# A change to a kernel

A Trainium2 kernel in Tile for eight cores. Each change is traced through the code before it is run; then its result is given, and at the end why.

## The reference

~~~python
import jax, jax.numpy as jnp
from jax import lax
import numpy as np
D_MODEL = 1024
BATCH = 1
SEQ = 1024
DEPTH = 1
D_MIX = D_MODEL
D_CONV = D_MIX // 2
D_RET = D_MIX - D_CONV
N_RET_HEADS = 4
RET_HEAD_DIM = D_RET // N_RET_HEADS
CONV_WIDTH = 31
CHUNK = 128
D_FF = ((8 * D_MODEL // 3 + 255) // 256) * 256
D_PLE = 256
ROPE_BASE = 10000.0
EPS = 1e-6
D_IN = 2 * D_CONV + 4 * D_RET
kernel_name = "hymba_conformer_retention_block"
def rmsnorm(x, w):
    xf = x.astype(jnp.float32)
    y = xf * lax.rsqrt(jnp.mean(xf * xf, axis=-1, keepdims=True) + EPS)
    return (y * w.astype(jnp.float32)).astype(x.dtype)
def layernorm(x, w, b):
    xf = x.astype(jnp.float32)
    mu = jnp.mean(xf, axis=-1, keepdims=True)
    var = jnp.mean(jnp.square(xf - mu), axis=-1, keepdims=True)
    y = (xf - mu) * lax.rsqrt(var + EPS)
    return (y * w.astype(jnp.float32) + b.astype(jnp.float32)).astype(x.dtype)
def rotary(t, pos):
    half = t.shape[-1] // 2
    freqs = ROPE_BASE ** (-jnp.arange(half, dtype=jnp.float32) / half)
    ang = pos[:, None] * freqs[None, :]
    cos = jnp.cos(ang)[None, :, None, :]
    sin = jnp.sin(ang)[None, :, None, :]
    t1, t2 = t[..., :half], t[..., half:]
    return jnp.concatenate([t1 * cos - t2 * sin, t1 * sin + t2 * cos], axis=-1)
def conformer_conv(u_a, u_b, dw_w, dw_b, ln_w, ln_b):
    u = u_a * jax.nn.sigmoid(u_b)
    y = lax.conv_general_dilated(
        u, dw_w[:, None, :].astype(u.dtype), window_strides=(1,),
        padding=[(CONV_WIDTH - 1, 0)],
        dimension_numbers=("NWC", "WIO", "NWC"),
        feature_group_count=D_CONV)
    y = y + dw_b
    y = layernorm(y, ln_w, ln_b)
    return jax.nn.silu(y)
def chunkwise_retention(q, k, v):
    b, s, h, dh = q.shape
    nc = s // CHUNK
    log_g = jnp.log(1.0 - 2.0 ** (-5.0 - jnp.arange(h, dtype=jnp.float32)))
    idx = jnp.arange(CHUNK, dtype=jnp.float32)
    rel = idx[:, None] - idx[None, :]
    decay_in = jnp.where(rel >= 0, jnp.exp(log_g[:, None, None] * jnp.maximum(rel, 0.0)), 0.0)
    q_decay = jnp.exp(log_g[:, None] * (idx + 1.0))[None, :, :, None]
    k_decay = jnp.exp(log_g[:, None] * (CHUNK - 1.0 - idx))[None, :, :, None]
    chunk_decay = jnp.exp(log_g * CHUNK)[None, :, None, None]
    def to_chunks(t):
        return t.reshape(b, nc, CHUNK, h, dh).transpose(1, 0, 3, 2, 4)
    def step(state, qkv):
        qc, kc, vc = qkv
        scores = jnp.einsum("bhid,bhjd->bhij", qc, kc) * decay_in[None]
        inner = jnp.einsum("bhij,bhjd->bhid", scores, vc)
        cross = jnp.einsum("bhid,bhde->bhie", qc, state) * q_decay
        new_state = state * chunk_decay + jnp.einsum("bhjd,bhje->bhde", kc * k_decay, vc)
        return new_state, inner + cross
    state0 = jnp.zeros((b, h, dh, dh), jnp.float32)
    _, out = lax.scan(step, state0, (to_chunks(q), to_chunks(k), to_chunks(v)))
    return out.transpose(1, 0, 3, 2, 4).reshape(b, s, h, dh)
def retention_group(hq, hk, hv, hg):
    b, s, _ = hq.shape
    shp = (b, s, N_RET_HEADS, RET_HEAD_DIM)
    pos = jnp.arange(s, dtype=jnp.float32)
    q = rotary(hq.reshape(shp).astype(jnp.float32), pos)
    k = rotary(hk.reshape(shp).astype(jnp.float32), pos) * (RET_HEAD_DIM ** -0.5)
    v = hv.reshape(shp).astype(jnp.float32)
    o = chunkwise_retention(q, k, v)
    o = o * lax.rsqrt(jnp.mean(o * o, axis=-1, keepdims=True) + EPS)
    o = o.reshape(b, s, D_RET).astype(hg.dtype)
    return jax.nn.silu(hg) * o
def setup_float32(seed: int = 0) -> dict:
    key = jax.random.key(0)
    ks = jax.random.split(key, 20)
    f32 = jnp.float32
    def nrm(k, shape, scale):
        return jax.random.normal(k, shape, f32) * scale
    def gain(k, shape):
        return 1.0 + 0.01 * jax.random.normal(k, shape, f32)
    L = DEPTH
    return {
        "x": nrm(ks[0], (BATCH, SEQ, D_MODEL), 1.0),
        "p": nrm(ks[1], (DEPTH, BATCH, SEQ, D_PLE), 1.0),
        "mix_pre_norm": gain(ks[2], (L, D_MODEL)),
        "w_in": nrm(ks[3], (L, D_MODEL, D_IN), D_MODEL ** -0.5),
        "conv_dw_w": nrm(ks[4], (L, CONV_WIDTH, D_CONV), CONV_WIDTH ** -0.5),
        "conv_dw_b": nrm(ks[5], (L, D_CONV), 0.01),
        "conv_ln_w": gain(ks[6], (L, D_CONV)),
        "conv_ln_b": nrm(ks[7], (L, D_CONV), 0.01),
        "w_out": nrm(ks[8], (L, D_MIX, D_MODEL), D_MIX ** -0.5),
        "mix_post_norm": gain(ks[9], (L, D_MODEL)),
        "ffn_pre_norm": gain(ks[10], (L, D_MODEL)),
        "w_ffn_gate": nrm(ks[11], (L, D_MODEL, D_FF), D_MODEL ** -0.5),
        "w_ffn_up": nrm(ks[12], (L, D_MODEL, D_FF), D_MODEL ** -0.5),
        "w_ffn_down": nrm(ks[13], (L, D_FF, D_MODEL), D_FF ** -0.5),
        "ffn_post_norm": gain(ks[14], (L, D_MODEL)),
        "w_ple_gate": nrm(ks[15], (L, D_MODEL, D_MODEL), D_MODEL ** -0.5),
        "w_ple_proj": nrm(ks[16], (L, D_PLE, D_MODEL), D_PLE ** -0.5),
        "ple_post_norm": gain(ks[17], (L, D_MODEL)),
    }
def reference_float32(x, p, mix_pre_norm, w_in, conv_dw_w, conv_dw_b, conv_ln_w, conv_ln_b,
              w_out, mix_post_norm, ffn_pre_norm, w_ffn_gate, w_ffn_up, w_ffn_down,
              ffn_post_norm, w_ple_gate, w_ple_proj, ple_post_norm):
    for i in range(DEPTH):
        h = rmsnorm(x, mix_pre_norm[i])
        u = h @ w_in[i]
        c0, c1 = D_CONV, 2 * D_CONV
        u_a, u_b = u[..., :c0], u[..., c0:c1]
        hq = u[..., c1:c1 + D_RET]
        hk = u[..., c1 + D_RET:c1 + 2 * D_RET]
        hv = u[..., c1 + 2 * D_RET:c1 + 3 * D_RET]
        hg = u[..., c1 + 3 * D_RET:]
        y_conv = conformer_conv(u_a, u_b, conv_dw_w[i], conv_dw_b[i], conv_ln_w[i], conv_ln_b[i])
        y_ret = retention_group(hq, hk, hv, hg)
        y = jnp.concatenate([y_conv, y_ret], axis=-1) @ w_out[i]
        x = x + rmsnorm(y, mix_post_norm[i])
        h = rmsnorm(x, ffn_pre_norm[i])
        f = (jax.nn.silu(h @ w_ffn_gate[i]) * (h @ w_ffn_up[i])) @ w_ffn_down[i]
        x = x + rmsnorm(f, ffn_post_norm[i])
        e = jax.nn.sigmoid(x @ w_ple_gate[i]) * (p[i].astype(x.dtype) @ w_ple_proj[i])
        x = x + rmsnorm(e, ple_post_norm[i])
    return x
_drawn_inputs = setup_float32
def setup_float32(seed=0):
    import zlib
    import numpy as np
    out = dict(_drawn_inputs(seed))
    spreads = {}
    factors = {'mix_pre_norm': 12.188,
     'conv_dw_b': 15.701,
     'conv_ln_w': 36.962,
     'conv_ln_b': 38.432,
     'mix_post_norm': 32.619,
     'ffn_pre_norm': 39.768,
     'ffn_post_norm': 175.449,
     'ple_post_norm': 200.0}
    for name, (base, spread) in spreads.items():
        noise = np.random.default_rng([zlib.crc32(name.encode()), seed]).standard_normal(out[name].shape)
        drawn = base * np.exp(spread * noise) if base else spread * noise
        out[name] = __import__('jax').numpy.asarray(drawn.astype(out[name].dtype))
    for name, factor in factors.items():
        out[name] = (out[name] * factor).astype(out[name].dtype)
    return out
def setup_inputs():
    return {k: jnp.asarray(v).astype(jnp.bfloat16) for k, v in setup_float32(0).items()}
def reference(**inputs):
    out = reference_float32(**{k: v.astype(jnp.float32) for k, v in inputs.items()})
    return jax.tree.map(lambda v: v.astype(jnp.bfloat16), out)
~~~

## The kernel

This version passes the check below.

~~~python
import contextlib
import numpy as np
import ml_dtypes
from concourse import bass, mybir
from concourse.replica_groups import get_cc_xor_peer_info
F32 = mybir.dt.float32
BF16 = mybir.dt.bfloat16
F16 = mybir.dt.float16
ACT = mybir.ActivationFunctionType
OP = mybir.AluOpType
EPS = 1e-6
GROUPS = [list(range(8))]
def input_shard_spec():
    heads = ("core_a", "core_b")
    return {"conv_dw_w": (None, None, heads), "conv_dw_b": (None, heads)}
def _tables():
    half = 64
    pos = np.arange(1024, dtype=np.float32)
    freqs = (10000.0 ** (-np.arange(half, dtype=np.float32) / half)).astype(np.float32)
    ang = pos[:, None] * freqs[None, :]
    cs = np.concatenate([np.cos(ang), np.sin(ang)], axis=1).astype(np.float32)
    cs = cs.reshape(2, 4, 128, 128).transpose(0, 2, 1, 3).astype(np.float16)
    tbl = np.zeros((8, 128, 10), np.float32)
    i = np.arange(512, dtype=np.float64).reshape(4, 128).T
    for core in range(8):
        h, hf = core // 2, core % 2
        g = 1.0 - 2.0 ** (-5.0 - h)
        tbl[core, :, 0:4] = g ** (-(i + 1.0)) * 128.0 ** -0.5
        tbl[core, :, 4:8] = EPS * g ** (-2.0 * (i + 1.0))
        tbl[core, :, 8] = hf * g ** 512.0
        tbl[core, :, 9] = hf
    ident = np.eye(128, dtype=np.float32)
    mask = np.triu(np.ones((128, 128), np.float32))
    return cs, tbl, ident, mask
def kernel(tc, ins, outs):
    nc = tc.nc
    cs_np, tbl_np, ident_np, mask_np = _tables()
    cs_d = nc.inline_tensor(cs_np, name="cs_tab")
    tbl_d = nc.inline_tensor(tbl_np, name="core_tab")
    im_d = nc.inline_tensor(np.concatenate(
        [ident_np.astype(ml_dtypes.bfloat16), mask_np.astype(ml_dtypes.bfloat16),
         ident_np.astype(np.float16).view(ml_dtypes.bfloat16)], axis=1), name="im_tab")
    pid = nc.sync.partition_id()
    half = nc.sync.snap(pid % 2)
    head = nc.sync.snap(pid // 2)
    gpid = nc.gpsimd.partition_id()
    gslot = nc.gpsimd.snap((gpid // 2) * 2)
    with tc.sbuf_pool(name="persist", bufs=1) as P, tc.sbuf_pool(name="stat", bufs=4) as ST, \
            tc.psum_pool(name="ps", bufs=2) as PS, tc.psum_pool(name="pacc", bufs=1) as PA:
        _body(tc, nc, ins, outs[0], P, ST, PS, PA, cs_d, tbl_d, im_d, pid, half, head, gslot)
def _body(tc, nc, ins, out, P, ST, PS, PA, cs_d, tbl_d, im_d, pid, half, head, gslot):
    ENG = mybir.EngineType
    sync_dep = mybir.DependencyInfo(mybir.DependencyClass.Sync, mybir.DependencyReason.DATA)
    t = {}
    t["stream"] = []
    def wload(o, i):
        stream = t["stream"]
        d = nc.sync.dma_start(out=o, in_=i)
        if len(stream) >= 4:
            tc.add_manual_dep(d.ins, stream[-4].ins.name, sync_dep, reason="bounded prefetch")
        stream.append(d)
    order = {ENG.PE, ENG.Activation, ENG.DVE, ENG.Pool}
    with tc.manual_schedule(engines=order):
        _phases(tc, nc, ins, P, ST, PS, PA, cs_d, tbl_d, im_d, pid, half, head, gslot, wload, t)
    allx, x4 = t["allx"], t["x4"]
    sets = [range(1, 3), range(4, 7), range(3, 8, 4)]
    kind = {r: i for i, q in enumerate(sets) for r in q}
    with tc.collective(replica_groups=GROUPS, shared_outs=[a[:] for a in allx], sems=6) as cc:
        for arm in tc.SwitchCoreId([ENG.Pool, ENG.SP, ENG.Activation]):
            rank = arm.logical % 8
            peer = get_cc_xor_peer_info(arm.logical, rank, node_id_4=arm.node_id_4)
            if rank != 0:
                for n in range(2):
                    cc.remote_dma(allx[n][:, rank, :], x4[n][:], remote_sem=cc.sems[3 * n + kind[rank]],
                                  pid=peer.peer_pid, routing_id=peer.peer_routing_id, dma_engine_mask=peer.peer_dma_mask)
            else:
                cc.wait_entry_barrier(synchronizes=[])
                masks = [get_cc_xor_peer_info(arm.logical + r, r, node_id_4=arm.node_id_4).peer_dma_mask for r in range(8)]
                count = [bin(q).count("1") for q in masks]
                for n in range(2):
                    for f, ranks in enumerate(sets):
                        cc.wait_inc(cc.sems[3 * n + f], sum(count[r] for r in ranks),
                                    acquire=[allx[n][:, ranks.start:ranks.stop:ranks.step, :]])
                out_v = out[0].rearrange("(p r) d -> p r d", r=8)
                pieces = [(None, n) for n in range(2)] + [(q, n) for n in range(2) for q in sets]
                for i, (q, n) in enumerate(pieces):
                    q = q or range(0, 1)
                    src = x4[n][:].unsqueeze(1) if q[0] == 0 else allx[n][:, q.start:q.stop:q.step, :]
                    eng = nc.sync if i % 2 == 0 else nc.scalar
                    eng.dma_start(out=out_v[:, q.start:q.stop:q.step, 512 * n:512 * n + 512], in_=src)
    t["pools"].close()
def _phases(tc, nc, ins, P, ST, PS, PA, cs_d, tbl_d, im_d, pid, half, head, gslot, wload, t):
    x, p = ins["x"], ins["p"]
    ds = bass.ds
    mm = nc.tensor.matmul
    V, A, G, T = nc.vector, nc.scalar, nc.gpsimd, nc.tensor
    im = P.tile([128, 384], BF16, name="im")
    ident = im[:, 0:128]
    mask = im[:, 128:256]
    ident16 = im[:, 256:384].bitcast(F16)
    tbl = P.tile([128, 10], F32, name="tbl")
    vecs_r = P.tile([64, 128], BF16, name="vecs_r")
    vecs = P.tile([128, 64], F32, name="vecs")
    expo = P.tile([128, 8], F32, name="expo")
    warm = P.tile([128, 1], F32, name="warm")
    wz = P.tile([128, 512], BF16, name="wz")
    ones_r = P.tile([1, 128], BF16, name="ones_r")
    bcr = P.tile([3, 1024], BF16, name="bcr")
    bc = P.tile([128, 3, 1024], BF16, name="bc")
    w_out = [P.tile([128, 8, 512], BF16, name=f"w_out{n}") for n in range(2)]
    w_g = P.tile([128, 8, 2816], BF16, name="w_g")
    w_u = P.tile([128, 8, 2816], BF16, name="w_u")
    w_pp = P.tile([128, 2, 1024], BF16, name="w_pp")
    xo = P.tile([128, 1024], BF16, name="xo")
    po = P.tile([128, 256], BF16, name="po")
    rc = [P.tile([128, 8, 32], F16, name=f"rc{i}") for i in range(2)]
    rr = P.tile([128, 8, 64], F16, name="rr")
    s_in = P.tile([128, 128], BF16, name="s_in")
    pproj = P.tile([128, 1024], F32, name="pproj")
    yT = P.tile([128, 4, 128], F16, name="yT")
    pT2 = P.tile([128, 2, 128], BF16, name="pT2")
    identf = P.tile([128, 128], F32, name="identf")
    ones_f = P.tile([128, 128], F32, name="ones_f")
    pj = [PA.tile([128, 512], F32, name=f"acc{n}") for n in range(2)]
    def keep_warm(n, ps):
        for _ in range(n):
            mm(ps[:], lhsT=wz[:, 0:128], rhs=wz[:], start=True, stop=True)
    def hs(n):
        return slice(512 * n, 512 * n + 512)
    def bcast_mm(i, n, tag):
        ps = PS.tile([128, 512], F32, name=tag)
        mm(ps[:], lhsT=ident[0:i + 1, i:i + 1].broadcast_to([i + 1, 128]), rhs=bcr[0:i + 1, hs(n)], start=True, stop=True)
        return ps
    def bcast(i, n, tag):
        ps = bcast_mm(i, n, tag)
        A.copy(bc[:, i, hs(n)], ps[:])
    with tc.sbuf_pool(name="ph1", bufs=1) as Q, tc.sbuf_pool(name="ph1r", bufs=2) as QR, \
            tc.collective(replica_groups=GROUPS, shared_outs=[rc[0][:], rc[1][:], s_in[:], rr[:], w_out[0][:], w_out[1][:]], sems=6) as cc:
        xs = Q.tile([128, 4, 1024], BF16, name="xs")
        xh = Q.tile([32, 1024], BF16, name="xh")
        w_in = Q.tile([128, 8, 6, 128], BF16, name="w_in")
        cs16 = Q.tile([128, 4, 128], F16, name="cs16")
        cs = Q.tile([128, 4, 128], F32, name="cs")
        G.memset(expo[:], -0.5)
        wpp_v = ins["w_ple_proj"][0].rearrange("(k p) c -> p k c", p=128)
        A.dma_start(out=im[:], in_=im_d[:, :])
        A.dma_start(out=w_pp[:, 0, :], in_=wpp_v[:, 0, :])
        A.dma_start(out=vecs_r[0:8, :], in_=ins["mix_pre_norm"][0, :].rearrange("(k p) -> k p", p=128))
        A.dma_start(out=vecs_r[25:56, :], in_=ins["conv_dw_w"][0, :, :])
        A.dma_start(out=vecs_r[24:25, :], in_=ins["conv_dw_b"][:, :])
        G.dma_start(out=vecs_r[8:16, :], in_=ins["ffn_pre_norm"][0, :].rearrange("(k p) -> k p", p=128))
        G.dma_start(out=vecs_r[16:20, :], in_=ins["conv_ln_w"][0, :].rearrange("(k p) -> k p", p=128))
        G.dma_start(out=vecs_r[20:24, :], in_=ins["conv_ln_b"][0, :].rearrange("(k p) -> k p", p=128))
        G.dma_start(out=bcr[0:1, :], in_=ins["mix_post_norm"][0:1, :])
        for c in range(4):
            nc.sync.dma_start(out=xs[:, c, :], in_=x[0, ds(half * 512 + c * 128, 128), :])
        w_in_v = ins["w_in"][0].rearrange("(k p) (s c) -> p k s c", p=128, c=512)
        SLOT = {"b": 0, "a": 1, "k": 2, "v": 3, "q": 4, "g": 5}
        for nm, s in (("b", 1), ("a", 0), ("k", 3), ("v", 4), ("q", 2), ("g", 5)):
            nc.sync.dma_start(out=w_in[:, :, SLOT[nm], :], in_=w_in_v[:, :, s, ds(head * 128, 128)])
            if nm == "b":
                nc.sync.dma_start(out=xh[:], in_=x[0, ds(half * 480, 32), :])
            if nm == "a":
                nc.sync.dma_start(out=tbl[:], in_=tbl_d[ds(pid, 1), :, :].rearrange("o p c -> (o p) c"))
            if nm == "v":
                nc.sync.dma_start(out=cs16[:], in_=cs_d[ds(half, 1), :, :, :].rearrange("o p c f -> (o p) c f"))
        nc.sync.dma_start(out=po[:], in_=p[0, 0].rearrange("(q r) d -> q r d", r=8)[:, ds(pid, 1), :].rearrange("q o d -> q (o d)"))
        nc.sync.dma_start(out=xo[:], in_=x[0].rearrange("(q r) d -> q r d", r=8)[:, ds(pid, 1), :].rearrange("q o d -> q (o d)"))
        wo_v = ins["w_out"][0].rearrange("(k p) c -> p k c", p=128)
        wload(w_pp[:, 1, :], wpp_v[:, 1, :])
        for n in range(2):
            wload(w_out[n][:, ds(half * 4, 4), :], wo_v[:, ds(half * 4, 4), hs(n)])
        wg_v = ins["w_ffn_gate"][0].rearrange("(k p) c -> p k c", p=128)
        wu_v = ins["w_ffn_up"][0].rearrange("(k p) c -> p k c", p=128)
        for j in range(0, 2816, 512):
            e = min(j + 512, 2816)
            kn = 1024 // (e - j)
            for w, v in ((w_g, wg_v), (w_u, wu_v)):
                for k in range(0, 8, kn):
                    wload(w[:, k:k + kn, j:e], v[:, k:k + kn, j:e])
        V.memset(wz[:], 0.0)
        A.activation(warm[:], expo[:, 0:1], ACT.Silu)
        G.memset(ones_r[:], 1.0)
        G.memset(ones_f[:], 1.0)
        sst = Q.tile([128, 5], F32, name="sst")
        rs = Q.tile([128, 5], F32, name="rs")
        G.memset(sst[:], 1.0)
        on16 = Q.tile([128, 128], F16, name="on16")
        onesb = Q.tile([128, 128], BF16, name="onesb")
        epst = Q.tile([64, 1], F32, name="epst")
        G.memset(on16[:], 1.0 / 512)
        G.memset(onesb[:], 1.0)
        G.memset(epst[:], EPS)
        G.tensor_copy(identf[:], ident)
        for i, nm in enumerate(("ffn_post_norm", "ple_post_norm")):
            G.dma_start(out=bcr[i + 1:i + 2, :], in_=ins[nm][0:1, :])
        keep_warm(7, pj[0])
        xT = Q.tile([128, 8, 544], BF16, name="xT")
        w16 = w_in[:].rearrange("p k s c -> p (k s c)").bitcast(F16).rearrange("p (k s c) -> p k s c", s=6, c=128)
        vb = Q.tile([128, 8], BF16, name="vb")
        rsb = Q.tile([128, 2, 4], BF16, name="rsb")
        dgr = Q.tile([128, 2, 4, 128], BF16, name="dgr")
        dgh = Q.tile([32, 32], F32, name="dgh")
        v05 = Q.tile([128, 31], F32, name="v05")
        def transp_in(src, n, off):
            tp = PS.tile([128, 8, 128], BF16, name="tp")
            for k in range(8):
                T.transpose(tp[:, k, 0:n], src[:, k * 128:(k + 1) * 128], ident[0:n, 0:n])
            V.tensor_copy(xT[:, :, off:off + n], tp[:, :, 0:n])
        def sumsq(c, src, n):
            junk = QR.tile([128, 1024], BF16, name="junk1")
            A.activation(junk[0:n, :], src, ACT.Square, scale=1.0 / 32, accum_out=sst[0:n, c:c + 1])
        def rs_pow(lo, hi):
            G.tensor_scalar(rs[:, lo:hi], sst[:, lo:hi], EPS, None, op0=OP.add)
            G.tensor_tensor(rs[:, lo:hi], rs[:, lo:hi], expo[:, lo:hi], op=OP.pow)
        def scale_w(nm, k0, k1):
            V.tensor_tensor(w16[:, k0:k1, SLOT[nm], :], w_in[:, k0:k1, SLOT[nm], :],
                            vb[:, k0:k1].unsqueeze(2).broadcast_to([128, k1 - k0, 128]), op=OP.mult)
        def scale_w_act(nm, lo, hi):
            for k in range(lo, hi):
                A.activation(w16[:, k, SLOT[nm], :], w_in[:, k, SLOT[nm], :], ACT.Copy, scale=vecs[:, k:k + 1])
        def scale_w_pool(nm, lo, hi):
            for k in range(lo, hi):
                G.tensor_scalar(w16[:, k, SLOT[nm], :], w_in[:, k, SLOT[nm], :], vecs[:, k:k + 1], 1.0, op0=OP.mult, op1=OP.mult)
        transp_in(xs[:, 0, :], 128, 32)
        sumsq(0, xs[:, 0, :], 128)
        transp_in(xs[:, 1, :], 128, 160)
        sumsq(1, xs[:, 1, :], 128)
        transp_in(xs[:, 2, :], 128, 288)
        sumsq(2, xs[:, 2, :], 128)
        vps = PS.tile([128, 64], BF16, name="B")
        T.transpose(vps[:, 0:56], vecs_r[0:56, :], ident[0:56, 0:56])
        V.tensor_copy(vb[:], vps[:, 0:8])
        V.tensor_copy(vecs[:, 0:56], vps[:, 0:56])
        V.tensor_scalar(v05[:], vps[:, 25:56], 0.5, None, op0=OP.mult)
        transp_in(xs[:, 3, :], 128, 416)
        sumsq(3, xs[:, 3, :], 128)
        NP = 24
        diag = Q.tile([128, NP, 128], BF16, name="diag")
        def diags(lo, hi):
            for j in range(lo, hi):
                G.tensor_scalar(diag[:, j, :], ident, vecs[:, 25 + j:26 + j], 0.5, op0=OP.mult, op1=OP.mult)
        diags(0, 3)
        scale_w("b", 0, 2)
        scale_w_act("b", 4, 8)
        scale_w("b", 2, 4)
        transp_in(xh[:], 32, 0)
        rs_pow(0, 4)
        diags(3, 4)
        scale_w("a", 0, 4)
        scale_w("a", 4, 8)
        sumsq(4, xh[:], 32)
        rs_pow(4, 5)
        V.tensor_copy(rsb[:, 0, :], rs[:, 0:4])
        V.tensor_tensor(rsb[:, 1, :], rs[:, 0:4], rsb[:, 0, :], op=OP.subtract)
        for i in range(2):
            V.tensor_tensor(dgr[:, i, :, :], ident.unsqueeze(1).broadcast_to([128, 4, 128]),
                            rsb[:, i, :].unsqueeze(2).broadcast_to([128, 4, 128]), op=OP.mult)
        V.tensor_scalar(dgh[:], identf[0:32, 0:32], rs[0:32, 4:5], tbl[0:32, 9:10], op0=OP.mult, op1=OP.mult)
        u = Q.tile([128, 544], F16, name="u")
        th = Q.tile([128, 544], F32, name="th")
        bb = Q.tile([128, 544], F32, name="bb")
        aa = Q.tile([128, 544], F32, name="aa")
        rb = Q.tile([128, 544], F32, name="rb")
        psb, psa = pj
        for ps, s in ((psb, 0), (psa, 1)):
            for k in range(8):
                mm(ps[:], lhsT=w16[:, k, s, :], rhs=xT[:, k, 32:544], start=(k == 0), stop=(k == 7))
        rps = PS.tile([128, 512], F32, name="B")
        for i in range(2):
            mm(rps[:], lhsT=onesb[:], rhs=dgr[:, i, :, :].rearrange("p c f -> p (c f)"), start=(i == 0), stop=(i == 1))
        psh = PS.tile([128, 64], F32, name="B")
        for s in range(2):
            for k in range(8):
                mm(psh[:, 32 * s:32 * s + 32], lhsT=w16[:, k, s, :], rhs=xT[:, k, 0:32], start=(k == 0), stop=(k == 7))
        rph = PS.tile([128, 32], F32, name="tp")
        mm(rph[:], lhsT=ones_f[0:32, :], rhs=dgh[:], start=True, stop=True)
        scale_w_act("k", 0, 8)
        scale_w("v", 0, 4)
        scale_w("v", 4, 8)
        V.tensor_tensor(cs[:], cs16[:], rs[:, 0:4].unsqueeze(2).broadcast_to([128, 4, 128]), op=OP.mult)
        A.copy(rb[:, 32:544], rps[:])
        A.copy(rb[:, 0:32], rph[:])
        V.tensor_tensor(bb[:, 32:544], psb[:], rb[:, 32:544], op=OP.mult)
        V.tensor_tensor(bb[:, 0:32], psh[:, 0:32], rb[:, 0:32], op=OP.mult)
        A.activation(th[:], bb[:], ACT.Tanh, scale=0.5)
        V.tensor_tensor(aa[:, 32:544], psa[:], rb[:, 32:544], op=OP.mult)
        V.tensor_tensor(aa[:, 0:32], psh[:, 32:64], rb[:, 0:32], op=OP.mult)
        V.scalar_tensor_tensor(u[:], th[:], 1.0, aa[:], op0=OP.add, op1=OP.mult)
        vr = Q.tile([128, 4], F32, name="vr")
        V.tensor_tensor(vr[:], rs[:, 0:4], tbl[:, 0:4], op=OP.mult)
        diags(4, 14)
        scale_w_pool("q", 4, 8)
        diags(14, NP)
        scale_w_act("q", 0, 4)
        scale_w_act("g", 0, 4)
        k_rot = Q.tile([128, 4, 128], F16, name="k_rot")
        q_rot = Q.tile([128, 4, 128], F16, name="q_rot")
        v_sc = Q.tile([128, 4, 128], BF16, name="v_sc")
        sg = Q.tile([128, 4, 128], F32, name="sg")
        kT = Q.tile([128, 4, 128], F16, name="kT")
        qT = Q.tile([128, 4, 128], F16, name="qT")
        pT = Q.tile([128, 4, 128], BF16, name="pT")
        s_bf = Q.tile([128, 4, 128], BF16, name="s_bf")
        s0 = Q.tile([128, 128], BF16, name="s0")
        sso = Q.tile([128, 4], F32, name="sso")
        yr = Q.tile([128, 8, 64], F16, name="yr")
        rrv = rr[:].rearrange("p (g h) f -> p g (h f)", h=2)
        def proj2(c, slot):
            ps = PS.tile([128, 2, 2, 128], F32, name="A")
            for i in range(2):
                proj_half(ps, i, c, slot)
            return ps
        def proj_half(ps, i, c, slot):
            for k in range(8):
                mm(ps[:, i, :, :].rearrange("p a f -> p (a f)"), lhsT=xT[:, k, 32 + (c + i) * 128:160 + (c + i) * 128],
                   rhs=w16[:, k, slot:slot + 2, :].rearrange("p s c -> p (s c)"), start=(k == 0), stop=(k == 7))
        def rotary(ps, c, dst):
            src = ps[:, :, 0, :].rearrange("p b (h f) -> p b h f", f=64)
            a = QR.tile([128, 2, 2, 64], F32, name="rot_a")
            b = QR.tile([128, 2, 2, 64], F32, name="rot_b")
            V.tensor_tensor(a[:], src, cs[:, c:c + 2, 0:64].unsqueeze(2).broadcast_to([128, 2, 2, 64]), op=OP.mult)
            V.tensor_tensor(b[:], src, cs[:, c:c + 2, 64:128].unsqueeze(2).broadcast_to([128, 2, 2, 64]), op=OP.mult)
            V.tensor_tensor(dst[:, c:c + 2, 0:64], a[:, :, 0, :], b[:, :, 1, :], op=OP.subtract)
            V.tensor_tensor(dst[:, c:c + 2, 64:128], a[:, :, 1, :], b[:, :, 0, :], op=OP.add)
        def transp2(src, dst, c):
            tp = PS.tile([128, 2, 128], F16, name="tp")
            for i in range(2):
                T.transpose(tp[:, i, :], src[:, c + i, :], ident16)
            A.copy(dst[:, c:c + 2, :], tp[:])
        def v_scale(ps, c):
            for i in range(2):
                A.activation(v_sc[:, c + i, :], ps[:, i, 1, :], ACT.Copy, scale=vr[:, c + i:c + i + 1])
        def silus(ps, c):
            for i in range(2):
                A.activation(sg[:, c + i, :], ps[:, i, 1, :], ACT.Silu, scale=rs[:, c + i:c + i + 1])
        def scores(c):
            sc = PS.tile([128, 2, 128], F32, name="B")
            for i in range(2):
                mm(sc[:, i, :], lhsT=kT[:, c + i, :], rhs=qT[:, c + i, :], start=True, stop=True)
            V.tensor_tensor(pT[:, c:c + 2, :], sc[:], mask.unsqueeze(1).broadcast_to([128, 2, 128]), op=OP.mult)
        def o_mm(c):
            o_ps = PS.tile([128, 2, 128], F32, name="A")
            for i in range(2):
                mm(o_ps[:, i, :], lhsT=pT[:, c + i, :], rhs=v_sc[:, c + i, :], start=True, stop=False)
                if c + i > 0:
                    mm(o_ps[:, i, :], lhsT=qT[:, c + i, :], rhs=s_bf[:, c + i - 1, :], start=False, stop=False)
                mm(o_ps[:, i, :], lhsT=qT[:, c + i, :], rhs=s0[:], start=False, stop=True)
            return o_ps
        def o_stat(o_ps, c):
            for i in range(2):
                junk = QR.tile([128, 128], BF16, name="junk2")
                A.activation(junk[:], o_ps[:, i, :], ACT.Square, scale=128.0 ** -0.5, accum_out=sso[:, c + i:c + i + 1])
            G.tensor_tensor(sso[:, c:c + 2], sso[:, c:c + 2], tbl[:, 4 + c:6 + c], op=OP.add)
            G.tensor_tensor(sso[:, c:c + 2], sso[:, c:c + 2], expo[:, 0:2], op=OP.pow)
        def o_out(o_ps, c):
            on = QR.tile([128, 2, 128], F16, name="on")
            for i in range(2):
                V.scalar_tensor_tensor(on[:, i, :], o_ps[:, i, :], sso[:, c + i:c + i + 1], sg[:, c + i, :], op0=OP.mult, op1=OP.mult)
            return on
        def o_transp(on, c):
            tp = PS.tile([128, 2, 128], F16, name="tp")
            for i in range(2):
                T.transpose(tp[:, i, :], on[:, i, :], ident16)
            A.copy(yr[:, :, 16 * c:16 * c + 32], tp[:].rearrange("p i (q s) -> p s (i q)", s=8))
        NG, NV = 0, 31 - NP
        accs = [Q.tile([128, 256], F32, name=f"acc_dve{i}") for i in range(2)]
        ycs = [Q.tile([128, 8, 32], F16, name=f"yc{i}") for i in range(2)]
        cps = [PA.tile([128, 256], F32, name=f"acc{i}") for i in range(2)]
        def uv(j, h):
            return u[:, 2 + j + 256 * h:258 + j + 256 * h]
        def taps(h, lo, hi):
            for j in range(lo, hi):
                mm(cps[h][:], lhsT=diag[:, j, :], rhs=uv(j, h), start=(j == 0), stop=(j == NP - 1))
        def etaps(eng, lo, hi, h):
            for j in range(lo, hi):
                if j == NP:
                    eng.tensor_scalar(accs[h][:], uv(j, h), v05[:, j:j + 1], vecs[:, 24:25], op0=OP.mult, op1=OP.add)
                else:
                    eng.scalar_tensor_tensor(accs[h][:], uv(j, h), v05[:, j:j + 1], accs[h][:], op0=OP.mult, op1=OP.add)
        def vtaps(lo, hi):
            for j in range(NP + NG + lo, NP + NG + hi):
                for h in range(2):
                    etaps(V, j, j + 1, h)
        def conv_send(h):
            V.tensor_tensor(ycs[h][:], cps[h][:].rearrange("p (f s) -> p s f", s=8), accs[h][:].rearrange("p (f s) -> p s f", s=8), op=OP.add)
            cc.remote_dma_broadcast_einops(rc[h][:], ycs[h][:], remote_sem=cc.sems[h], rearrange="R p S f -> S p R f")
            cc.wait_inc(cc.sems[h], 16, acquire=[rc[h][:]])
        for j in range(NP, NP + NG):
            for h in range(2):
                etaps(G, j, j + 1, h)
        ln = [{}, {}]
        def ln_a(h):
            r = ln[h]
            r["v"] = rc[h][:].rearrange("p (g h) f -> p g (h f)", h=2)
            gram = PS.tile([64, 66], F32, name="B")
            r["mu"] = PS.tile([128, 1, 64], F32, name="A")
            for g in range(4):
                mm(gram[:, 64:65], lhsT=r["v"][:, g, :], rhs=on16[:, 0:1], start=(g == 0), stop=(g == 3))
            for g in range(4):
                mm(gram[:, 0:64], lhsT=r["v"][:, g, :], rhs=r["v"][:, g, :], start=(g == 0), stop=(g == 3))
            for g in range(4):
                mm(r["mu"][:, 0, :], lhsT=on16[:], rhs=r["v"][:, g, :], start=(g == 0), stop=(g == 3))
            mc = QR.tile([64, 1], F32, name="mc")
            m2 = QR.tile([64, 1], F32, name="m2")
            e2 = QR.tile([64, 1], F32, name="e2")
            vv = QR.tile([64, 1], F32, name="vv")
            jg = QR.tile([128, 128], BF16, name="junk2")
            V.tensor_copy(mc[:], gram[:, 64:65])
            V.scalar_tensor_tensor(jg[0:64, 0:64], gram[:, 0:64], 1.0 / 512, identf[0:64, 0:64], op0=OP.mult, op1=OP.mult, accum_out=e2[:])
            V.tensor_scalar(m2[:], mc[:], mc[:], -EPS, op0=OP.mult, op1=OP.add)
            V.scalar_tensor_tensor(vv[:], e2[:], m2[:], epst[:], op0=OP.subtract, op1=OP.max)
            r["rsl"] = QR.tile([64, 1], F32, name="rsl")
            G.tensor_tensor(r["rsl"][:], vv[:], expo[0:64, 0:1], op=OP.pow)
        def ln_e(h):
            r = ln[h]
            r["cen"] = bb[:, 256 * h:256 * h + 256].rearrange("p (g f) -> p g f", g=4)
            V.tensor_tensor(r["cen"], r["v"], r["mu"][:].broadcast_to([128, 4, 64]), op=OP.subtract)
        def ln_g(h):
            r = ln[h]
            dgl = r["dgl"] = QR.tile([64, 64], F32, name="dgl")
            V.tensor_scalar(dgl[:], identf[0:64, 0:64], r["rsl"][:], None, op0=OP.mult)
        def ln_c(h):
            r = ln[h]
            r["rlb"] = PS.tile([128, 1, 64], F32, name="B")
            mm(r["rlb"][:, 0, :], lhsT=ones_f[0:64, :], rhs=r["dgl"][:], start=True, stop=True)
        def ln_n(h):
            r = ln[h]
            r["nrm"] = rb[:, 256 * h:256 * h + 256].rearrange("p (g f) -> p g f", g=4)
            V.tensor_tensor(r["nrm"], r["cen"], r["rlb"][:].broadcast_to([128, 4, 64]), op=OP.mult)
        def ln_d(h):
            nrm = ln[h]["nrm"]
            for g in range(4):
                A.activation(yT[:, g, :].rearrange("p (h x f) -> p h x f", h=2, x=2)[:, :, h, :],
                             nrm[:, g, :].rearrange("p (h f) -> p h f", h=2), ACT.Silu,
                             scale=vecs[:, 16 + g:17 + g], bias=vecs[:, 20 + g:21 + g])
        kv0 = proj2(0, 2)
        scale_w("g", 4, 8)
        rotary(kv0, 0, k_rot)
        v_scale(kv0, 0)
        vtaps(0, 1)
        kv2 = proj2(2, 2)
        v_scale(kv2, 2)
        rotary(kv2, 2, k_rot)
        qg0 = proj2(0, 4)
        transp2(k_rot, kT, 0)
        s_ps = PS.tile([128, 4, 128], F32, name="B")
        for r in (3, 0, 1, 2):
            for c in range(r + 1):
                mm(s_ps[:, r, :], lhsT=k_rot[:, c, :], rhs=v_sc[:, c, :], start=(c == 0), stop=(c == r))
        A.copy(s_bf[:], s_ps[:])
        for arm in tc.SwitchCoreId([mybir.EngineType.Pool]):
            peer = get_cc_xor_peer_info(arm.logical, 1, node_id_4=arm.node_id_4)
            back = get_cc_xor_peer_info(arm.logical ^ 1, 1, node_id_4=arm.node_id_4)
            cc.remote_dma(s_in[:], s_bf[:, 3, :], remote_sem=cc.sems[2], pid=peer.peer_pid,
                          routing_id=peer.peer_routing_id, dma_engine_mask=peer.peer_dma_mask)
            cc.wait_inc(cc.sems[2], bin(back.peer_dma_mask).count("1"), acquire=[s_in[:]])
        rotary(qg0, 0, q_rot)
        silus(qg0, 0)
        vtaps(1, 3)
        qg2 = PS.tile([128, 2, 2, 128], F32, name="A")
        proj_half(qg2, 0, 2, 4)
        transp2(k_rot, kT, 2)
        proj_half(qg2, 1, 2, 4)
        transp2(q_rot, qT, 0)
        taps(0, 0, 3)
        rotary(qg2, 2, q_rot)
        scores(0)
        silus(qg2, 2)
        G.tensor_scalar(s0[:], s_in[:], tbl[:, 8:9], None, op0=OP.mult)
        for arm in tc.SwitchCoreId([mybir.EngineType.Pool]):
            mine = arm.logical % 2 * 4
            peer = get_cc_xor_peer_info(arm.logical, 1, node_id_4=arm.node_id_4)
            for n in range(2):
                cc.remote_dma(w_out[n][:, mine:mine + 4, :], w_out[n][:, mine:mine + 4, :], remote_sem=cc.sems[4 + n],
                              pid=peer.peer_pid, routing_id=peer.peer_routing_id, dma_engine_mask=peer.peer_dma_mask)
        taps(0, 3, 11)
        transp2(q_rot, qT, 2)
        vtaps(3, 4)
        taps(0, 11, 16)
        scores(2)
        o0 = o_mm(0)
        o_stat(o0, 0)
        vtaps(4, 6)
        taps(0, 16, NP)
        o2 = o_mm(2)
        o_stat(o2, 2)
        for arm in tc.SwitchCoreId([mybir.EngineType.Pool]):
            other = 4 - arm.logical % 2 * 4
            back = get_cc_xor_peer_info(arm.logical ^ 1, 1, node_id_4=arm.node_id_4)
            for n in range(2):
                cc.wait_inc(cc.sems[4 + n], bin(back.peer_dma_mask).count("1"), acquire=[w_out[n][:, other:other + 4, :]])
        on0 = o_out(o0, 0)
        vtaps(6, NV)
        taps(1, 0, 10)
        o_transp(on0, 0)
        conv_send(0)
        on2 = o_out(o2, 2)
        taps(1, 10, NP)
        kw = PA.tile([128, 512], F32, name="acc0")
        conv_send(1)
        o_transp(on2, 2)
        cc.remote_dma_broadcast_einops(rr[:], yr[:], remote_sem=cc.sems[3], rearrange="R p S f -> S p R f")
        cc.wait_inc(cc.sems[3], 16, acquire=[rr[:]])
        tpp = PS.tile([128, 2, 128], BF16, name="tp")
        for k in range(2):
            T.transpose(tpp[:, k, :], po[:, 128 * k:128 * k + 128], ident)
        V.tensor_copy(pT2[:], tpp[:])
        keep_warm(1, kw)
        ln_a(0)
        ln_e(0)
        keep_warm(2, kw)
        bcast(0, 0, "tp")
        bcast(0, 1, "tp")
        ln_g(0)
        ln_a(1)
        ln_c(0)
        ln_n(0)
        ln_d(0)
        ln_e(1)
        yacc = [PA.tile([128, 512], F32, name="acc0"), PA.tile([128, 256], F32, name="acc1"), PS.tile([128, 256], F32, name="A")]
        yparts = [(yacc[0][:], 0, 512), (yacc[1][:], 512, 768), (yacc[2][:], 768, 1024)]
        def wo(half_k, g0, g1, parts, first, last):
            for g in range(g0, g1):
                lhsT = yT[:, g, :] if half_k == 0 else rrv[:, g, :]
                for ps, c0, c1 in parts:
                    o = c0 % 512
                    mm(ps, lhsT=lhsT, rhs=w_out[c0 // 512][:, 4 * half_k + g, o:o + c1 - c0],
                       start=(first and g == 0), stop=(last and g == 3))
        wo(1, 0, 2, yparts, True, False)
        ln_g(1)
        ln_c(1)
        ln_n(1)
        ln_d(1)
        wo(1, 2, 4, yparts, True, False)
        wo(0, 0, 2, yparts, False, True)
        for part in yparts:
            wo(0, 2, 4, [part], False, True)
    pools = contextlib.ExitStack()
    t["pools"] = pools
    Q = pools.enter_context(tc.sbuf_pool(name="ph2", bufs=1))
    QR = pools.enter_context(tc.sbuf_pool(name="ph2r", bufs=2))
    w_d1 = Q.tile([128, 14, 1024], BF16, name="w_d1")
    w_d = [w_d1[:, f, :] for f in range(14)] + [w_u[:, f, 0:1024] for f in range(8)]
    wd_v = ins["w_ffn_down"][0].rearrange("(k p) c -> p k c", p=128)
    for j in range(14):
        wload(w_d1[:, j, :], wd_v[:, j, :])
    w_pg = w_g[:, :, 0:1024]
    def pow_rs(parts, eps):
        t0 = ST.tile([128, 1], F32, name="t0")
        G.tensor_scalar(t0[:], parts[0][:], eps, None, op0=OP.add)
        for q in parts[1:]:
            G.tensor_tensor(t0[:], t0[:], q[:], op=OP.add)
        r = ST.tile([128, 1], F32, name="r")
        G.tensor_tensor(r[:], t0[:], expo[:, 0:1], op=OP.pow)
        return r
    def row_stat(src, n=512, scale=1.0 / 32):
        s = ST.tile([128, 1], F32, name="ssy")
        j1 = QR.tile([128, 512], BF16, name="junk")
        A.activation(j1[:, 0:n], src, ACT.Square, scale=scale, accum_out=s[:])
        return s
    wf = Q.tile([128, 8], F32, name="wf")
    G.tensor_scalar(wf[:], vecs[:, 8:16], 1.0 / 64, None, op0=OP.mult)
    yw = Q.tile([128, 1024], F16, name="yw")
    ssy = [row_stat(ps, c1 - c0, 1.0 / 512) for ps, c0, c1 in yparts]
    for ps, c0, c1 in yparts:
        V.scalar_tensor_tensor(yw[:, c0:c1], ps, 1.0 / 16, bc[:, 0, c0:c1], op0=OP.mult, op1=OP.mult)
    tps = [PS.tile([128, 4, 128], F32, name="tp") for _ in range(2)]
    def residual_t(src, idn, first):
        for b in range(2):
            for k in range(4):
                c = 512 * b + 128 * k
                mm(tps[b][:, k, :], lhsT=src[:, c:c + 128], rhs=idn, start=(first and k == 0), stop=(not first and k == 3))
    residual_t(xo, ident, True)
    bcast(1, 0, "B")
    bcast(1, 1, "B")
    ppj = [PA.tile([128, 512], F32, name=f"acc{n}") for n in range(2)]
    for n in range(2):
        for k in range(2):
            mm(ppj[n][:], lhsT=pT2[:, k, :], rhs=w_pp[:, k, hs(n)], start=(k == 0), stop=(k == 1))
    r1 = pow_rs(ssy, EPS / 256)
    dg1 = Q.tile([128, 128], F16, name="dg1")
    V.tensor_scalar(dg1[:], identf[:], r1[:], None, op0=OP.mult)
    residual_t(yw, dg1[:], False)
    h2T = Q.tile([128, 8, 128], F16, name="h2T")
    for k in range(4):
        A.activation(h2T[:, k, :], tps[0][:, k, :], ACT.Copy, scale=wf[:, k:k + 1])
    V.tensor_tensor(h2T[:, 4:8, :], tps[1][:], wf[:, 4:8].unsqueeze(2).broadcast_to([128, 4, 128]), op=OP.mult)
    x2 = Q.tile([128, 1024], F16, name="x2")
    for n in range(2):
        V.scalar_tensor_tensor(x2[:, hs(n)], yw[:, hs(n)], r1[:], xo[:, hs(n)], op0=OP.mult, op1=OP.add)
    ssx = [row_stat(x2[:, hs(n)]) for n in range(2)]
    for n in range(2):
        A.mul(pproj[:, hs(n)], ppj[n][:], 0.5)
    r2 = pow_rs(ssx, EPS)
    dg2 = Q.tile([128, 128], F32, name="dg2")
    V.tensor_scalar(dg2[:], identf[:], r2[:], 64.0, op0=OP.mult, op1=OP.mult)
    r2b = Q.tile([128, 1, 128], F32, name="r2b")
    ppw = Q.tile([128, 1024], F32, name="ppw")
    dps = [PA.tile([128, 512], F32, name=f"acc{n}") for n in range(2)]
    nf = 22
    hid = Q.tile([128, 22, 128], F16, name="hid")
    groups = [(j, min(j + 4, nf)) for j in range(0, nf, 4)]
    for (j, e) in groups:
        gp = PS.tile([128, 4, 128], F32, name="A")
        up = PS.tile([128, 4, 128], F32, name="B")
        korder = ((0,), (1,), (4, 5, 6, 7), (2, 3)) if j == 0 else (range(8),)
        for w, ps in ((w_g, gp), (w_u, up)):
            split = len(korder) > 1 and w is w_g
            for ks in korder if split else (range(8),):
                for f in range(j, e):
                    for k in ks:
                        mm(ps[:, f - j, :], lhsT=w[:, k, 128 * f:128 * f + 128], rhs=h2T[:, k, :],
                           start=(k == 0 and (f == j or not split)), stop=(k == 3 and f == e - 1 if split else k == 7))
            if j == 0 and w is w_u:
                r2p = PS.tile([128, 128], F32, name="tp")
                mm(r2p[:], lhsT=ones_f[:], rhs=dg2[:], start=True, stop=True)
                A.copy(r2b[:, 0, :], r2p[:])
        w = e - j
        r2x = r2b[:].broadcast_to([128, w, 128])
        gn = QR.tile([128, 4, 128], F32, name="gn")
        V.tensor_tensor(gn[:, 0:w, :], gp[:, 0:w, :], r2x, op=OP.mult)
        A.activation(gn[:, 0:w, :], gn[:, 0:w, :], ACT.Silu)
        un = QR.tile([128, 4, 128], F32, name="un")
        V.tensor_tensor(un[:, 0:w, :], up[:, 0:w, :], r2x, op=OP.mult)
        V.scalar_tensor_tensor(hid[:, j:e, :], gn[:, 0:w, :], 1.0 / 64, un[:, 0:w, :], op0=OP.mult, op1=OP.mult)
        if j == 4:
            wpg_v = ins["w_ple_gate"][0].rearrange("(k p) c -> p k c", p=128)
            for i in range(8):
                wload(w_u[:, i, 0:1024], wd_v[:, 14 + i, :])
            for n in range(2):
                for i in range(0, 8, 2):
                    wload(w_g[:, i:i + 2, hs(n)], wpg_v[:, i:i + 2, hs(n)])
    dlast = PS.tile([128, 256], F32, name="A")
    dparts = [(dps[0][:], 0, 512), (dps[1][:, 0:256], 512, 768), (dlast[:], 768, 1024)]
    for lo, hi in [(f, f + 2) for f in range(0, 18, 2)] + [(18, 22)]:
        for ps, c0, c1 in dparts:
            for f in range(lo, hi):
                mm(ps, lhsT=hid[:, f, :], rhs=w_d[f][:, c0:c1], start=(f == 0), stop=(f == nf - 1))
    fw = Q.tile([128, 1024], F16, name="fw")
    ssf = []
    for ps, c0, c1 in dparts:
        ssf.append(row_stat(ps, c1 - c0, 1.0 / 512))
        V.scalar_tensor_tensor(fw[:, c0:c1], ps, 1.0 / 16, bc[:, 1, c0:c1], op0=OP.mult, op1=OP.mult)
    tps = [PS.tile([128, 4, 128], F32, name="tp") for _ in range(2)]
    residual_t(x2, ident16, True)
    bcast(2, 0, "B")
    bcast(2, 1, "B")
    wps = PS.tile([128, 512], F32, name="A")
    keep_warm(2, wps)
    r3 = pow_rs(ssf, EPS / 4096 / 256)
    G.tensor_tensor(ppw[:], pproj[:], bc[:, 2, :], op=OP.mult)
    dg3 = Q.tile([128, 128], BF16, name="dg3")
    V.tensor_scalar(dg3[:], identf[:], r3[:], None, op0=OP.mult)
    residual_t(fw, dg3[:], False)
    x3T = Q.tile([128, 8, 128], BF16, name="x3T")
    for k in (0, 2):
        A.copy(x3T[:, k:k + 2, :], tps[0][:, k:k + 2, :])
    V.tensor_copy(x3T[:, 4:8, :], tps[1][:])
    x3 = Q.tile([128, 1024], F32, name="x3")
    for n in range(2):
        V.scalar_tensor_tensor(x3[:, hs(n)], fw[:, hs(n)], r3[:], x2[:, hs(n)], op0=OP.mult, op1=OP.add)
    parts = [(0, 256), (256, 512), (512, 832), (832, 1024)]
    eps_ = [PS.tile([128, c1 - c0], F32, name=tag) for tag, (c0, c1) in zip("AABB", parts)]
    for ka, kb in ((0, 2), (2, 8)):
        for ps, (c0, c1) in zip(eps_, parts):
            for k in range(ka, kb):
                mm(ps[:], lhsT=x3T[:, k, :], rhs=w_pg[:, k, c0:c1], start=(k == 0), stop=(k == 7))
    ew = ppw
    tn = Q.tile([128, 1024], F32, name="tn")
    en = Q.tile([128, 1024], F32, name="en")
    sse = [None] * 4
    def gate(i):
        c0, c1 = parts[i]
        A.activation(tn[:, c0:c1], eps_[i][:], ACT.Tanh, scale=0.5)
        V.scalar_tensor_tensor(en[:, c0:c1], tn[:, c0:c1], 1.0, pproj[:, c0:c1], op0=OP.add, op1=OP.mult)
    def gate_sq(i):
        c0, c1 = parts[i]
        sse[i] = row_stat(en[:, c0:c1], c1 - c0)
    def gate_w(c0, c1):
        V.scalar_tensor_tensor(ew[:, c0:c1], tn[:, c0:c1], 1.0, ppw[:, c0:c1], op0=OP.add, op1=OP.mult)
    gate(0)
    gate_w(0, 256)
    gate(1)
    gate_sq(0)
    gate_w(256, 512)
    gate(2)
    gate_sq(1)
    gate(3)
    gate_sq(2)
    s1 = ST.tile([128, 1], F32, name="ssy")
    j2 = QR.tile([128, 512], BF16, name="junk")
    c0, c1 = parts[3]
    V.scalar_tensor_tensor(j2[:, 0:c1 - c0], en[:, c0:c1], 1.0 / 1024, en[:, c0:c1], op0=OP.mult, op1=OP.mult, accum_out=s1[:])
    sse[3] = s1
    gate_w(512, 1024)
    r4 = pow_rs(sse, EPS)
    x4 = [Q.tile([128, 512], BF16, name=f"x4{n}") for n in range(2)]
    for n in range(2):
        V.scalar_tensor_tensor(x4[n][:], ew[:, hs(n)], r4[:], x3[:, hs(n)], op0=OP.mult, op1=OP.add)
    t["x4"], t["allx"] = x4, w_out
~~~

## The check

Each version is built for the chip and then run in the instruction-level simulator with its race detector on. The run must end, and the outputs must be finite and agree with the reference within bounds. A version can fail by a data race, a semaphore race, a deadlock, NaN or inf, wrong values, a read of memory that it has not written, or a refusal by the build. The simulator fills memory that was never written with NaN and refuses most reads of bytes that still belong to an earlier tile. Tile gives a tile its slot at its first write; tiles of one tag take their slots in the order in which the code first writes them, while other ready work may be reordered; a deadlock over slots is found when the kernel is built.

## Change 1, to the kernel above

~~~diff
--- before.py
+++ after.py
@@ -208,8 +208,7 @@
                 T.transpose(tp[:, k, 0:n], src[:, k * 128:(k + 1) * 128], ident[0:n, 0:n])
             V.tensor_copy(xT[:, :, off:off + n], tp[:, :, 0:n])
         def sumsq(c, src, n):
-            junk = QR.tile([128, 1024], BF16, name="junk1")
-            A.activation(junk[0:n, :], src, ACT.Square, scale=1.0 / 32, accum_out=sst[0:n, c:c + 1])
+            A.activation(w_u[0:n, 7, 1792:2816], src, ACT.Square, scale=1.0 / 32, accum_out=sst[0:n, c:c + 1])
         def rs_pow(lo, hi):
             G.tensor_scalar(rs[:, lo:hi], sst[:, lo:hi], EPS, None, op0=OP.add)
             G.tensor_tensor(rs[:, lo:hi], rs[:, lo:hi], expo[:, lo:hi], op=OP.pow)
@@ -235,7 +234,7 @@
         V.tensor_scalar(v05[:], vps[:, 25:56], 0.5, None, op0=OP.mult)
         transp_in(xs[:, 3, :], 128, 416)
         sumsq(3, xs[:, 3, :], 128)
-        NP = 24
+        NP, NG = 21, 5
         diag = Q.tile([128, NP, 128], BF16, name="diag")
         def diags(lo, hi):
             for j in range(lo, hi):
@@ -293,7 +292,6 @@
         scale_w_pool("q", 4, 8)
         diags(14, NP)
         scale_w_act("q", 0, 4)
-        scale_w_act("g", 0, 4)
         k_rot = Q.tile([128, 4, 128], F16, name="k_rot")
         q_rot = Q.tile([128, 4, 128], F16, name="q_rot")
         v_sc = Q.tile([128, 4, 128], BF16, name="v_sc")
@@ -363,7 +361,8 @@
             for i in range(2):
                 T.transpose(tp[:, i, :], on[:, i, :], ident16)
             A.copy(yr[:, :, 16 * c:16 * c + 32], tp[:].rearrange("p i (q s) -> p s (i q)", s=8))
-        NG, NV = 0, 31 - NP
+        NV = 31 - NP - NG
+        pacc = Q.tile([128, 512], F32, name="pacc")
         accs = [Q.tile([128, 256], F32, name=f"acc_dve{i}") for i in range(2)]
         ycs = [Q.tile([128, 8, 32], F16, name=f"yc{i}") for i in range(2)]
         cps = [PA.tile([128, 256], F32, name=f"acc{i}") for i in range(2)]
@@ -374,7 +373,7 @@
                 mm(cps[h][:], lhsT=diag[:, j, :], rhs=uv(j, h), start=(j == 0), stop=(j == NP - 1))
         def etaps(eng, lo, hi, h):
             for j in range(lo, hi):
-                if j == NP:
+                if j == NP + NG:
                     eng.tensor_scalar(accs[h][:], uv(j, h), v05[:, j:j + 1], vecs[:, 24:25], op0=OP.mult, op1=OP.add)
                 else:
                     eng.scalar_tensor_tensor(accs[h][:], uv(j, h), v05[:, j:j + 1], accs[h][:], op0=OP.mult, op1=OP.add)
@@ -386,9 +385,17 @@
             V.tensor_tensor(ycs[h][:], cps[h][:].rearrange("p (f s) -> p s f", s=8), accs[h][:].rearrange("p (f s) -> p s f", s=8), op=OP.add)
             cc.remote_dma_broadcast_einops(rc[h][:], ycs[h][:], remote_sem=cc.sems[h], rearrange="R p S f -> S p R f")
             cc.wait_inc(cc.sems[h], 16, acquire=[rc[h][:]])
-        for j in range(NP, NP + NG):
+        prods = {}
+        def prod(lo, hi):
+            for j in range(NP + lo, NP + hi):
+                prods[j] = QR.tile([128, 512], F32, name="prod")
+                A.activation(prods[j][:], u[:, 2 + j:514 + j], ACT.Copy, scale=v05[:, j:j + 1])
+        def padd(lo, hi):
+            for j in range(NP + lo, NP + hi):
+                G.tensor_tensor(pacc[:], prods[j - 1][:] if j == NP + 1 else pacc[:], prods[j][:], op=OP.add)
+        def join():
             for h in range(2):
-                etaps(G, j, j + 1, h)
+                V.tensor_tensor(accs[h][:], accs[h][:], pacc[:, 256 * h:256 * h + 256], op=OP.add)
         ln = [{}, {}]
         def ln_a(h):
             r = ln[h]
@@ -438,9 +445,14 @@
         scale_w("g", 4, 8)
         rotary(kv0, 0, k_rot)
         v_scale(kv0, 0)
+        scale_w_act("g", 0, 4)
         vtaps(0, 1)
         kv2 = proj2(2, 2)
         v_scale(kv2, 2)
+        prod(0, 2)
+        padd(1, 2)
+        prod(2, 3)
+        padd(2, 3)
         rotary(kv2, 2, k_rot)
         qg0 = proj2(0, 4)
         transp2(k_rot, kT, 0)
@@ -457,11 +469,13 @@
             cc.wait_inc(cc.sems[2], bin(back.peer_dma_mask).count("1"), acquire=[s_in[:]])
         rotary(qg0, 0, q_rot)
         silus(qg0, 0)
+        prod(3, 4)
         vtaps(1, 3)
         qg2 = PS.tile([128, 2, 2, 128], F32, name="A")
         proj_half(qg2, 0, 2, 4)
         transp2(k_rot, kT, 2)
         proj_half(qg2, 1, 2, 4)
+        prod(4, 5)
         transp2(q_rot, qT, 0)
         taps(0, 0, 3)
         rotary(qg2, 2, q_rot)
@@ -474,15 +488,16 @@
             for n in range(2):
                 cc.remote_dma(w_out[n][:, mine:mine + 4, :], w_out[n][:, mine:mine + 4, :], remote_sem=cc.sems[4 + n],
                               pid=peer.peer_pid, routing_id=peer.peer_routing_id, dma_engine_mask=peer.peer_dma_mask)
-        taps(0, 3, 11)
+        padd(3, 5)
+        taps(0, 3, 8)
         transp2(q_rot, qT, 2)
         vtaps(3, 4)
-        taps(0, 11, 16)
+        taps(0, 8, 12)
         scores(2)
         o0 = o_mm(0)
         o_stat(o0, 0)
-        vtaps(4, 6)
-        taps(0, 16, NP)
+        vtaps(4, NV)
+        taps(0, 12, 17)
         o2 = o_mm(2)
         o_stat(o2, 2)
         for arm in tc.SwitchCoreId([mybir.EngineType.Pool]):
@@ -491,12 +506,13 @@
             for n in range(2):
                 cc.wait_inc(cc.sems[4 + n], bin(back.peer_dma_mask).count("1"), acquire=[w_out[n][:, other:other + 4, :]])
         on0 = o_out(o0, 0)
-        vtaps(6, NV)
-        taps(1, 0, 10)
+        join()
+        taps(0, 17, NP)
+        taps(1, 0, 8)
         o_transp(on0, 0)
         conv_send(0)
         on2 = o_out(o2, 2)
-        taps(1, 10, NP)
+        taps(1, 8, NP)
         kw = PA.tile([128, 512], F32, name="acc0")
         conv_send(1)
         o_transp(on2, 2)
~~~

### Trace

1. The hunks in order.
   - `sumsq` drops the `junk1` tile and writes its elementwise output to `w_u[0:n, 7, 1792:2816]`.
   - `NP` goes from 24 to 21 and `NG` becomes 5. `diag` shrinks to 21 blocks.
   - `scale_w_act("g", 0, 4)` moves to after `v_scale(kv0, 0)`.
   - `NV` becomes 31 - NP - NG, and a tile `pacc` [128, 512] F32 is new.
   - The tap that sets `accs` and adds the bias is now `j == NP + NG`.
   - The Pool loop of `etaps` gives way to `prod` (ScalarE, tag `prod`, two slots), `padd` (Pool) and `join` (VectorE).
   - The calls of `prod`, `padd`, `join`, `taps` and `vtaps` are placed anew.

2. Tap coverage. `taps` for h=0 runs 0-3, 3-8, 8-12, 12-17 and 17-21; for h=1 it runs 0-8 and 8-21. Start falls on j=0 and stop on j=20, once per half. `prod` covers j=21 to 25. `vtaps` covers 0-1, 1-3, 3-4 and 4-5 from base 26, so j=26 to 30, and NV=5. The first, j=26, is the initialising `tensor_scalar` with the bias. The sum is 21+5+5=31. `diags(14, NP)` ends at 20, so every diagonal that is read has been made.

3. Numeric form of the products. `v05` holds half weights, and `u` holds (tanh+1)·a, so each product has the same factor as the old taps. `u[:, 2 + j:514 + j]` at j=25 ends at 539 of 544. Columns 0-255 of the product equal `uv(j, 0)` and 256-511 equal `uv(j, 1)`, which matches the slices in `join`. These terms agree with the old ones.

4. Are the two `prod` slots enough? `prod(0, 2)` fills both. `padd(1, 2)` writes `pacc` from `prods[21]` and `prods[22]`, its first write, and frees both slots. `prod(2, 3)` takes one and `padd(2, 3)` reads it. Later `prod(3, 4)` and `prod(4, 5)` hold two slots until `padd(3, 5)`. No third product is needed before a release, so no cycle over slots forms. Pool reads and writes SBUF only here.

5. Does `join` precede the send? It stands after `vtaps(4, NV)` and before `conv_send(0)` on VectorE, and Tile orders it after `padd(3, 5)` through `pacc`. `conv_send` reads `accs` and `cps` after that, and `taps(0, 17, NP)` comes before `conv_send(0)` in the code. Closed.

6. The moved scaling of slot g, k=0 to 3. Its first reader is `proj2(0, 4)`, which comes after it in the code. `kv0` and `kv2` read slots 2 and 3 only. No read of an unscaled g column arises.

7. Space in the first phase, in bytes. The persistent tiles come to about 132,990 with padding, the statistics pool to about 384. `ph1` with `diag` at 5,376 and `pacc` at 2,048 comes to about 68,130. `ph1r` holds rot_a, rot_b, on, junk2, dgl and prod, 5,120 per buffer, so 10,240 plus about 320 of small tiles. The total is near 212,070 against 208 KiB = 212,992, the usable size that the Trainium skill's SBUF page gives. It fits, with under 1 KiB left. PSUM tags are unchanged.

8. The scratch region in `w_u`. Who else writes `w_u[:, 7, 1792:2816]`? The loop `for j in range(0, 2816, 512)` loads it by `wload(w[:, k:k + kn, j:e], v[:, k:k + kn, j:e])`. At j=1536, e=2048 and kn=2, the last load covers k=6,7 and columns 1536-2047. At j=2048 the load covers 2048-2559. At j=2560, e=2816 and kn=4, k=4..7 covers 2560-2815. All of the scratch area is weight data.

9. Which comes first in the code? The load loop stands before `V.memset(wz[:], 0.0)`, and the calls `sumsq(0, ...)` to `sumsq(4, ...)` come after `keep_warm(7, pj[0])`. So the weight DMA is the earlier writer and the ScalarE Square the later one. Tile tracks write after write, so the Square waits for the DMA to land and then replaces the weights. This is ordered, so no race results.

10. Can that wait close a cycle? From the fifth on, each `wload` has a manual dependency on the DMA four back in `stream`, and the sources are DRAM inputs. None of the loads up to `w_u` needs ScalarE work. Its first loads go to `w_pp` and `w_out`, also without a prior reader on ScalarE. The ScalarE queue is held until the loads land, then goes on. This is slow but no deadlock.

11. Is the region restored before it is read? The only later write to `w_u` is `wload(w_u[:, i, 0:1024], wd_v[:, 14 + i, :])`, columns 0-1023. Columns 1792-2815 at k=7 keep the Squares. `sumsq(3)` leaves all 128 partitions as (x/32)², and `sumsq(4)` then replaces partitions 0-31 with those of `xh`.

12. The reader is `mm(ps[:, f - j, :], lhsT=w[:, k, 128 * f:128 * f + 128], ...)` with w = `w_u`. For f=14, columns 1792-1919 at k=7 are read; for f=21, 2688-2815. A middle trip, f=17, reads 2176-2303. So eight of the 22 hidden blocks use Squares with mean about 0.001 in place of weights of spread about 1/32. Block f=13 ends at column 1791 and is clean.

13. Size of the error. One eighth of the contraction is lost for 8/22 of the hidden units, so the up product there is off by about 35% in rms. The down product is then off by about sqrt(0.36·0.125), near 21%. Normalisation does not remove it, as it is not a common scale. `ffn_post_norm` has factor 175, so it enters the residual at about 37 against an output of rms near 266, and the gate input shifts too. All values stay finite, since the Squares are small and written.

14. Forecast: the tap split, the slots and the space close. The fault met on every schedule is the overwriting of the loaded up weights in `w_u[:, 7, 1792:2816]`, ordered by Tile and never undone. It should show as finite outputs that differ from the reference by more than rounding allows.

Verdict before the run: it gives wrong values (chance of passing: 4 in 100).

### Result

The version gave wrong values.

~~~text
AssertionError: relative error 2.949156e-01 > 2e-2
assert 0.2949156252149699 < 0.02
~~~

## Trying a fix

Steps 8 to 12 found this fault: the relative error 2.949156e-01 against the bound 2e-2 comes from `sumsq` overwriting loaded `w_u` weights. Its scratch needs 1024 BF16 columns that are rewritten before any read; `bc[0:n, 1, :]` supplies them without new space.

~~~diff
--- before.py
+++ after.py
@@ -209,5 +209,5 @@
             V.tensor_copy(xT[:, :, off:off + n], tp[:, :, 0:n])
         def sumsq(c, src, n):
-            A.activation(w_u[0:n, 7, 1792:2816], src, ACT.Square, scale=1.0 / 32, accum_out=sst[0:n, c:c + 1])
+            A.activation(bc[0:n, 1, :], src, ACT.Square, scale=1.0 / 32, accum_out=sst[0:n, c:c + 1])
         def rs_pow(lo, hi):
             G.tensor_scalar(rs[:, lo:hi], sst[:, lo:hi], EPS, None, op0=OP.add)
~~~

Row 1 of `bc` has no earlier writer, and `bcast(1, 0, "B")` and `bcast(1, 1, "B")` rewrite all 128 partitions and 1024 columns before `fw` reads them. The up weights stay as loaded. `bc` is a persistent tile already counted, so the space total is unchanged. The remaining risk is a second numeric fault in the new tap split that the large error hid; the recount of 21, 5 and 5 taps makes it small. Chance of passing: 93 in 100.

The patched version passed the check.

The run confirms that moving the scratch out of `w_u` removes the wrong values; it does not test each other hunk alone, and the patched version was not run on a chip. The patch cures the fault: the up weights stay as loaded, `junk1` stays removed, and no part of the change is given up. `pproj[0:n, :]` would also serve, since `A.mul(pproj[:, hs(n)], ppj[n][:], 0.5)` rewrites both halves before any read.

## Why change 1 failed

The rule comes from the code: the target of a discarded output must hold nothing that is read later without being written again. Before the change `junk1` was a tile of its own that nothing read, so the Squares could replace no data. A chip would compute the same wrong weights, since the order is fixed by the dependencies that Tile enforces.

The trace in hindsight. The forecast was right; steps 8, 9, 11 and 12 decided it. Step 4 holds as well: `padd(2, 3)` stands before `prod(3, 4)` and frees the slot of `prod(2, 3)`, so only the products of `prod(3, 4)` and `prod(4, 5)` are held until `padd(3, 5)`, and two slots are enough. The message gives only the overall relative error, so the trace's estimate by parts in step 13 stays unmeasured. The patched version keeps the tap split, the two `prod` slots and the place of `join`, and its pass bears them out together, not one by one.

To carry over. When a discarded elementwise output is moved from its own tile into a larger buffer, list every earlier write to those columns and every later read; an ordered overwrite of loaded weights raises no race and shows only as wrong values.
